# A change to a kernel

A Trainium2 kernel in raw Bass. Each change is traced through the code before it is run; then its result is given, and at the end why.

## The inputs

From the reference program:

~~~python
D_MODEL = 1024
BATCH = 1
SEQ = 512
DEPTH = 2
N_MIXERS = 2
N_GLA = (DEPTH + 1) // 2
N_POOL = DEPTH // 2
EPS = 1e-6
D_FF = 2816
GLA_HEADS = 4
GLA_KD = D_MODEL // 2
GLA_VD = D_MODEL
GLA_DK = GLA_KD // GLA_HEADS
GLA_DV = GLA_VD // GLA_HEADS
GATE_RANK = 16
GATE_TAU = 16.0
CHUNK = 64
POOL_WINDOWS = (2, 4, 8, 16)
POOL_GROUPS = len(POOL_WINDOWS)
POOL_GC = D_MODEL // POOL_GROUPS
MEM_LEN = 256
X_HEADS = 4
X_DH = D_MODEL // X_HEADS
kernel_name = "hybrid_gla_pool_macaron_memxattn"
_drawn_inputs = setup_inputs
def setup_inputs(seed: int = 0) -> dict:
    key = jax.random.key(seed)
    ks = iter(jax.random.split(key, 40))
    def nrm(shape, fan_in):
        return jax.random.normal(next(ks), shape, jnp.float32) * (fan_in ** -0.5)
    def gain(shape):
        return 1.0 + 0.02 * jax.random.normal(next(ks), shape, jnp.float32)
    def small(shape):
        return 0.01 * jax.random.normal(next(ks), shape, jnp.float32)
    D = D_MODEL
    return {
        "x": jax.random.normal(next(ks), (BATCH, SEQ, D), jnp.float32),
        "mem": jax.random.normal(next(ks), (BATCH, MEM_LEN, D), jnp.float32),
        "n_ffn1": gain((DEPTH, D)),
        "ffn1_w_gu": nrm((DEPTH, D, 2 * D_FF), D),
        "ffn1_w_down": nrm((DEPTH, D_FF, D), D_FF),
        "n_mix": gain((DEPTH, D)),
        "gla_w_in": nrm((N_GLA, D, 2 * GLA_KD + 2 * GLA_VD), D),
        "gla_w_g1": nrm((N_GLA, D, GATE_RANK), D),
        "gla_w_g2": nrm((N_GLA, GATE_RANK, GLA_KD), GATE_RANK),
        "gla_b_g": small((N_GLA, GLA_KD)),
        "gla_onorm": gain((N_GLA, GLA_DV)),
        "gla_w_out": nrm((N_GLA, GLA_VD, D), GLA_VD),
        "pool_w": nrm((N_POOL, POOL_GROUPS, POOL_GC, POOL_GC), POOL_GC),
        "pool_b": small((N_POOL, POOL_GROUPS, POOL_GC)),
        "pool_scale": gain((N_POOL, D)),
        "n_xattn": gain((DEPTH, D)),
        "n_mem": gain((DEPTH, D)),
        "x_w_q": nrm((DEPTH, D, D), D),
        "x_w_kv": nrm((DEPTH, D, 2 * D), D),
        "x_w_o": nrm((DEPTH, D, D), D),
        "n_ffn2": gain((DEPTH, D)),
        "ffn2_w_gu": nrm((DEPTH, D, 2 * D_FF), D),
        "ffn2_w_down": nrm((DEPTH, D_FF, D), D_FF),
        "n_final": gain((D,)),
    }
def setup_inputs(seed=0):
    import zlib
    import numpy as np
    out = dict(_drawn_inputs(seed))
    spreads = {}
    factors = {'n_ffn1': 4.032,
     'gla_b_g': 8.0,
     'gla_onorm': 5.109,
     'pool_b': 8.0,
     'pool_scale': 19.359,
     'n_xattn': 8.0,
     'n_mem': 8.0,
     'n_ffn2': 6.351,
     'n_final': 8.442}
    for name, (base, spread) in spreads.items():
        noise = np.random.default_rng([zlib.crc32(name.encode()), seed]).standard_normal(out[name].shape)
        drawn = base * np.exp(spread * noise) if base else spread * noise
        out[name] = __import__('jax').numpy.asarray(drawn.astype(out[name].dtype))
    for name, factor in factors.items():
        out[name] = (out[name] * factor).astype(out[name].dtype)
    return out
~~~

## The kernel

This version passes the check below. Parts that the changes do not touch are left out, as marked.

~~~python
from collections import namedtuple
from contextlib import ExitStack
import concourse.bass as bass
from concourse import mybir
F32 = mybir.dt.float32
F32R = mybir.dt.float32r
I32 = mybir.dt.int32
ALU = mybir.AluOpType
ACT = mybir.ActivationFunctionType
AX_X = mybir.AxisListType.X
P = 128
KB = 1024
def trunk(nc, io, out):
    _, SEQ, D = io.x.shape
    MEM = io.mem.shape[1]
    D_FF = io.ffn1_w_down.shape[1]
    T = SEQ // P
    C = D // P
# ... lines 19 to 23 left out
    TAU = 16.0
# ... lines 25 to 27 left out
    MT = MEM // P
    EPS = 1e-6
    WINDOWS = (2, 4, 8, 16)
    PAD = WINDOWS[-1]
# ... lines 32 to 34 left out
    at, slot_end, slot_rows = {}, [], []
    Place = namedtuple("Place", "slot part out")
    placed = {"parts": 0, "outs": 0}
    def place(name, parts, outs, rows=0):
        at[name] = Place(len(slot_end), placed["parts"], placed["outs"])
        placed["parts"] += parts
        placed["outs"] += outs
        if rows:
            slot_end.append(placed["parts"])
            slot_rows.append(rows)
# ... lines 45 to 63 left out
    def place_gla():
# ... lines 65 to 72 left out
        for pair in range(4):
            place(("OUT", 1, pair), 2, 2, 4)
        place_cross(0)
    def place_rest():
        place_ffn(1)
# ... lines 78 to 85 stand in the diff
        place(("in", m), 1, 0)
    place_ffn(0)
# ... lines 88 to 91 left out
    LAST = 8
    H_BASE = {0: 0, 1: 8, 2: 16, 3: 24, 4: 32, 6: 40, 7: 48}
    ctx = ExitStack()
    with ctx:
# ... lines 96 to 100 left out
        h_hi, h_lo = sb("h_hi", [P, C, SEQ], F32R), sb("h_lo", [P, C, SEQ], F32R)
        raw = sb("raw", [P, 2, C, COLS])
        w_hi, w_lo = sb("w_hi", [P, 2, C, COLS], F32R), sb("w_lo", [P, 2, C, COLS], F32R)
        rms = sb("rms", [P, SEQ])
        rms_tok = sb("rms_tok", [P, T])
# ... lines 106 to 108 left out
        ident, mask = sb("ident", [P, P]), sb("mask", [P, P])
# ... lines 110 to 114 left out
        inv_count = sb("inv_count", [P, 4, PAD])
# ... lines 116 to 128 left out
        def gain(f, c):
            name, layer = (("n_ffn1", 0), ("n_mix", 0), ("n_xattn", 0), ("n_ffn2", 0), ("n_ffn1", 1), ("n_mix", 1),
                           ("n_xattn", 1), ("n_ffn2", 1), ("n_final", 0))[f]
            return col(name, layer * C + c)
        sb("phase", [P, 120])
        def region(name, offset, shape, dt=F32):
            with ExitStack() as e:
                if offset:
                    e.enter_context(nc.sbuf_tensor(f"below_{name}", [P, offset // 4], F32))
                return e.enter_context(nc.sbuf_tensor(name, shape, dt))
# ... lines 139 to 148 left out
        S = region("S", 52 * KB, [P, 2, DV])
# ... lines 150 to 162 left out
        am_hi, am_lo = region("am_hi", 84 * KB, [P, T, P], F32R), region("am_lo", 86 * KB, [P, T, P], F32R)
        e = region("e", 88 * KB, [P, 2, SEQ])
        gate = (t, region("gate_odd", 92 * KB, [P, 2, SEQ]))
        mem_tok = (region("mem_tok0", 20 * KB, [P, MT, D]), region("mem_tok1", 88 * KB, [P, MT, D]))
        p_tok = region("p_tok", 0, [P, HEADS, T, MEM])
        pT_hi, pT_lo = region("pT_hi", 16 * KB, [P, MT, SEQ], F32R), region("pT_lo", 20 * KB, [P, MT, SEQ], F32R)
        xv_hi, xv_lo = region("xv_hi", 40 * KB, [P, MT, D], F32R), region("xv_lo", 48 * KB, [P, MT, D], F32R)
        m_hi, m_lo = region("m_hi", 28 * KB, [P, C, MEM], F32R), region("m_lo", 72 * KB, [P, C, MEM], F32R)
        mem_norm = ((m_hi, m_lo), (h_hi, h_lo))
        pT_odd_hi = region("pT_odd_hi", 24 * KB, [P, MT, SEQ], F32R)
        pT_odd_lo = region("pT_odd_lo", 36 * KB, [P, MT, SEQ], F32R)
        xk_hi, xk_lo = region("xk_hi", 56 * KB, [P, C, MEM], F32R), region("xk_lo", 64 * KB, [P, C, MEM], F32R)
# ... lines 175 to 185 stand in the diff
                cols_done cols_ready
                w_hi_ready w_lo_ready part_done evacuated x_ready h_hi_ready h_ready sq_ready sq_added
                norm_summed norm_root norm_ready tok_root rms_spread silu_done mid_hi_ready mid_ready
# ... lines 189 to 192 left out
                s_lo_ready v_hi_ready r_silu o_squared o_summed o_root o_rms o_spread o_scaled o_hi_ready o_lo_ready
                mem_loaded mem_squared mem_root mem_rms_ready mem_scaled mem_transposed m_hi_ready
# ... lines 195 to 204 stand in the diff
        first_w_loaded = [sem(f"first_w_loaded{r}") for r in range(3)]
        block = ctx.enter_context(nc.Block())
# ... lines 207 to 209 left out
        def x_final(f, m):
            if f in X_OUT:
                return sig.evacuated, at[X_OUT[f]].out + m + 1
            return sig.x_ready, C * X_COUNTED.index(f) + m + 1
        RMS_FEEDS = (0, 1, 3, 4, 5, 7)
        SUM_FEEDS = (3, 4, 7)
        SPREAD_FEEDS = (0, 1, 5)
        TOK_FEEDS = (0, 1, 2, 5, 6, LAST)
        UPDATE_ORDER = (0, 2, 1, 3, 4, 6, 5)
        UPDATES_BEFORE = (2, 4, 4, 4, 6, 7, 7)
# ... lines 220 to 225 stand in the diff
            return nc.tensor.matmul(out_ap, left[1], right[0], start=False, stop=last)
        @block.sync
        def _(sp):
# ... lines 229 to 232 left out
            def load(w, split_before, nrows, src):
                if split_before is not None:
                    sp.wait_ge(sig.w_lo_ready, split_before)
                sp.dma_start(raw[:, w % 2, 0:nrows, :], src).then_inc(raw_loaded[w % 2], 16)
# ... lines 237 to 242 left out
            def load_ffn(n):
# ... lines 244 to 247 left out
                if n == 0:
                    for r in range(4):
                        load_x(r)
                        part = slice(r * FIRST_ROWS, (r + 1) * FIRST_ROWS)
# ... lines 252 to 259 left out
                with sp.Fori(0, 2) as i:
                    for pair in range(2):
                        for g, (row, nrows) in enumerate(GROUPS):
                            s = 3 * pair + g
                            load(w0 + s, w0 + s - 1 + 6 * i, nrows,
                                 columns(down[layer], row, nrows, i * (2 * COLS) + pair * COLS))
            def load_cross_keys(i):
                for pair in range(4):
# ... lines 268 to 273 stand in the diff
                    load_fixed(("xq", i, pair), io.x_w_q[i], 0, C, pair * COLS)
                if i == 0:
# ... lines 276 to 286 left out
            for pair in range(4):
                load_fixed(("OUT", 1, pair), io.gla_w_out[0], 4, 4, pair * COLS)
            load_cross(0)
            load_ffn(1)
# ... lines 291 to 298 stand in the diff
                tile, half = piece % T, piece // T
# ... lines 300 to 304 left out
        def _(pool):
            nc.gpsimd.memset(ident[:], 0.0).then_inc(sig.consts_ready, 1)
# ... lines 307 to 311 left out
            nc.gpsimd.affine_select(out=ident[:], in_=ident[:], compare_op=ALU.not_equal, fill=1.0, base=0,
                                    pattern=[[-1, P]], channel_multiplier=1).then_inc(sig.identity_ready, 1)
            nc.gpsimd.affine_select(out=mask[:], in_=mask[:], compare_op=ALU.is_ge, fill=0.0, base=0,
# ... lines 315 to 353 stand in the diff
                    if m == 0:
                        if f > 1:
                            pool.wait_ge(sig.norm_summed, f - 1)
                        if f == 2:
                            pool.wait_ge(sig.at_lo_ready, HEADS)
                        nc.gpsimd.tensor_copy(acc[:], sq[:, 0, :]).then_inc(sig.sq_added, 1)
                    else:
                        pool.wait_ge(sig.sq_added, C * (f - 1) + m)
                        nc.gpsimd.tensor_tensor(acc[:], acc[:], sq[:, m % 2, :], ALU.add).then_inc(sig.sq_added, 1)
# ... lines 363 to 367 left out
            pool.wait_ge(sig.part_done, at["Q0"].part)
            pool.dma_start(g1[:], io.gla_w_g1[0].rearrange("(k p) r -> p k r", p=P)).then_inc(sig.gates_loaded, 16)
            pool.dma_start(g2[:], io.gla_w_g2[0]).then_inc(sig.gates_loaded, 16)
# ... lines 371 to 377 left out
            pool.dma_start(mem_tok[0][:], io.mem[0].rearrange("(t p) d -> p t d", p=P)).then_inc(sig.mem_loaded, 16)
            for f in (2, 3):
# ... lines 380 to 388 stand in the diff
        def _(pe):
            def chunk_bank(o):
                if o >= 4:
                    pe.wait_ge(sig.evacuated, o - 3)
                return o % 4
            def weights(s, kk, c):
                cs = slice(c * P, (c + 1) * P)
                return w_hi[:, s, kk, cs], w_lo[:, s, kk, cs]
            def project(name, right, nrows=C, k0=0, feed=None, n=SEQ, middle=None, new=None):
                w = at[name].slot
                pe.wait_ge(sig.w_lo_ready, w + 1)
# ... lines 400 to 421 left out
            def project_rows(name, left, tiles, middle=None):
                w = at[name].slot
                pe.wait_ge(sig.w_lo_ready, w + 1)
                for tt in range(tiles):
                    bank = chunk_bank(at[name].out + tt)
                    ts = slice(tt * P, (tt + 1) * P)
                    for kk in range(C):
                        last = three_products(ps[:, bank, 0:COLS], (left[0][:, kk, ts], left[1][:, kk, ts]),
                                              (w_hi[:, w % 2, kk, :], w_lo[:, w % 2, kk, :]), kk == 0, kk == C - 1)
                    last.then_inc(sig.part_done, 1)
                    if middle is not None and tt == 1:
                        middle()
# ... lines 434 to 619 left out
            def cross_keys(i, pairs):
                for pair in pairs:
                    project(("xk", i, pair), mem_norm[i], n=MEM, new=(sig.m_lo_ready, C * i) if pair == 0 else None)
# ... lines 623 to 698 left out
            def project_cross_out(i, pair):
                name = ("xo", i, pair)
                w = at[name].slot
                pe.wait_ge(sig.w_lo_ready, w + 1)
                for c in range(2):
                    bank = chunk_bank(at[name].out + c)
                    for kk in range(C):
                        if pair == 0 and c == 0 and kk % 2 == 0:
                            pe.wait_ge(sig.evacuated, at[("pv", i, kk // 2)].out + 2)
# ... lines 708 to 713 stand in the diff
            pe.wait_ge(sig.g_lo_ready, 1)
            for kk in range(C):
                last = three_products(ps[0:RANK, 6, :], (g1_hi[:, kk, :], g1_lo[:, kk, :]),
                                      (h_hi[:, kk, :], h_lo[:, kk, :]), kk == 0, kk == C - 1)
# ... lines 718 to 722 left out
            pe.wait_ge(sig.norm_ready, 2)
            pe.wait_ge(sig.tok_ready, TOK_FEEDS.index(1) + 1)
# ... lines 725 to 765 left out
            cross(0)
            ffn(1)
# ... lines 768 to 789 stand in the diff
                tile, half = piece % T, piece // T
# ... lines 791 to 804 left out
        def _(act):
            def hi_part(out_ap, in_ap, **kw):
                return nc.scalar.activation(out_ap, in_ap, ACT.Copy, **kw)
            def split_hi(s, loaded, done, nrows):
                act.wait_ge(raw_loaded[s], loaded)
                if done is not None:
                    act.wait_ge(sig.part_done, done)
                hi_part(w_hi[:, s, 0:nrows, :], raw[:, s, 0:nrows, :]).then_inc(sig.w_hi_ready, 1)
            def split_next(w):
                if w + 2 < SLOTS:
                    split_hi(w % 2, 16 * ((w + 2) // 2 + 1), slot_end[w], slot_rows[w + 2])
            def feed(f, m):
                act.wait_ge(*x_final(f, m))
                if f in H_BASE:
                    hi_part(h_hi[:, m, :], x[:, m, :], scale=gain(f, m)).then_inc(sig.h_hi_ready, 1)
                if C * (f - 1) + m >= 2:
                    act.wait_ge(sig.sq_added, C * (f - 1) + m - 1)
                nc.scalar.activation(sq[:, m % 2, :], x[:, m, :], ACT.Square).then_inc(sig.sq_ready, 1)
            def first_root():
                for tt in range(T):
                    if tt >= 2:
                        act.wait_ge(sig.tok_squared, tt - 1)
                    nc.scalar.activation((t, sq)[tt % 2][:].rearrange("p a b -> p (a b)"), x_tok[:, tt, :], ACT.Square,
                                         scale=float(D) ** -0.5, accum_out=rms_tok[:, tt:tt + 1])\
                      .then_inc(sig.tok_squared, 1)
                act.wait_ge(sig.tok_squared, T)
                nc.scalar.activation(rms_tok[:], rms_tok[:], ACT.Sqrt, bias=eps[:]).then_inc(sig.tok_root, 1)
            def norm_roots(f):
                act.wait_ge(sig.norm_summed, f)
                if f in SUM_FEEDS:
                    nc.scalar.activation(rms[:], ps[:, 4, :], ACT.Sqrt, bias=eps[:]).then_inc(sig.norm_root, 1)
# ... lines 836 to 839 left out
            def ffn(n, between=None):
# ... lines 841 to 846 left out
                with act.Fori(0, FC // 2) as j:
# ... lines 848 to 851 left out
                    for c in range(2):
                        act.wait_ge(sig.evacuated, o0 + c + 3 + 4 * j)
                        hi_part(mid_hi[:, 2 * j + c, :], t[:, c, :]).then_inc(sig.mid_hi_ready, 1)
# ... lines 855 to 860 stand in the diff
                    for g in range(len(GROUPS)):
                        if g == len(GROUPS) - 1:
                            for m in (2 * pair, 2 * pair + 1):
                                feed(FEED_AFTER[n], m)
                        split_next(at[("down", n, pair, g)].slot)
            def part(name, c):
                act.wait_ge(sig.part_done, at[name].part + c + 1)
# ... lines 868 to 893 left out
            def entering_q(h):
# ... lines 895 to 897 left out
                nc.scalar.activation(decay[:], b[:, h, :].rearrange("p (n c) -> p n c", c=CH)[:, :, CH - 1], ACT.Exp,
                                     scale=1.0 / TAU).then_inc(sig.decay_ready, 1)
# ... lines 900 to 928 left out
            def memory_scale(i):
                act.wait_ge(sig.mem_loaded, 16 * (i + 1))
                junk = (e, t)[i]
                for mt in range(MT):
                    if mt:
                        act.wait_ge(sig.mem_squared, MT * i + mt)
                    nc.scalar.activation(junk[:].rearrange("p a b -> p (a b)"), mem_tok[i][:, mt, :], ACT.Square,
                                         scale=float(D) ** -0.5, accum_out=mem_rms[:, mt:mt + 1])\
# ... lines 937 to 940 left out
                for mt in range(MT):
                    nc.scalar.activation(mem_tok[i][:, mt, :], mem_tok[i][:, mt, :], ACT.Copy,
                                         scale=mem_rms[:, mt:mt + 1]).then_inc(sig.mem_scaled, 1)
            def memory(i):
                for c in range(C):
                    act.wait_ge(sig.mem_transposed, C * i + c // 2 * 2 + 2)
                    hi_part(mem_norm[i][0][:, c, 0:MEM], ps[:, 4 + c // 2, (c % 2) * MEM:(c % 2 + 1) * MEM],
                            scale=col("n_mem", i * C + c)).then_inc(sig.m_hi_ready, 1)
            def cross_keys(i, pairs):
                for pair in pairs:
                    for c in range(2):
                        bank = part(("xk", i, pair), c)
                        hi_part(xk_hi[:, 2 * pair + c, :], ps[:, bank, 0:MEM]).then_inc(sig.xk_hi_ready, 1)
                    split_next(at[("xk", i, pair)].slot)
            def pool_output(m):
                o = at["pool"].out + m
                act.wait_ge(sig.evacuated, o)
                act.wait_ge(sig.part_done, at["pool"].part + m + 1)
                if m >= 2:
# ... lines 960 to 973 stand in the diff
                for tt in range(T):
                    nc.scalar.activation(p_tok[:, h, tt, :],
                                         ps[:, 4 + 2 * (h % 2) + tt // 2, (tt % 2) * MEM:(tt % 2 + 1) * MEM],
                                         ACT.Exp, bias=sbias[:, tt:tt + 1], scale=rms_tok[:, tt:tt + 1],
                                         accum_out=ssum[:, tt:tt + 1]).then_inc(sig.exp_done, 1)
            def p_split(i, h):
                n = HEADS * i + h
                act.wait_ge(sig.p_transposed, n + 1)
                if h >= 2:
                    act.wait_ge(sig.part_done, at[("pv", i, h - 2)].part + 2)
                hi_part(probs_T[h % 2][0][:], ps[:, 4 + 2 * (h % 2):6 + 2 * (h % 2), :])\
                    .then_inc(sig.pT_hi_ready, 1)
            def cross_values(i, h):
                for mt in range(MT):
                    bank = part(("xv", i, h), mt)
                    hi_part(xv_hi[:, mt, h * DH:(h + 1) * DH], ps[:, bank, 0:COLS]).then_inc(sig.xv_hi_ready, 1)
                split_next(at[("xv", i, h)].slot)
            def cross_outputs(i, h):
                for c in range(2):
                    bank = part(("pv", i, h), c)
                    hi_part(xo_hi[:, 2 * h + c, :], ps[:, bank, :]).then_inc(sig.xo_hi_ready, 1)
# ... lines 995 to 1130 left out
            ffn(1)
            memory_scale(1)
# ... lines 1133 to 1157 stand in the diff
            for piece in range(1, 2 * T, 2):
                tile, half = piece % T, piece // T
                act.wait_ge(sig.y_transposed, piece + 1)
                act.wait_ge(sig.tok_ready, len(TOK_FEEDS))
                nc.scalar.activation(y_tok[:, tile, half * 512:(half + 1) * 512], ps[:, OUT_BANK[piece], :], ACT.Copy,
                                     scale=rms_tok[:, tile:tile + 1]).then_inc(sig.y_out_by_act, 1)
# ... lines 1164 to 1167 left out
        def _(dve):
            def lo_part(out_ap, value, hi):
                return nc.vector.tensor_tensor(out_ap, value, hi.bitcast(F32), ALU.subtract)
            def scaled_lo_part(out_ap, value, scale, hi):
                return nc.vector.scalar_tensor_tensor(out_ap, value, scale, hi.bitcast(F32), ALU.mult, ALU.subtract)
# ... lines 1173 to 1176 left out
            def split_next(w):
                if w + 2 < SLOTS:
                    split_lo(w % 2, w + 3, slot_rows[w + 2])
            def part(name, c):
                dve.wait_ge(sig.part_done, at[name].part + c + 1)
                return (at[name].out + c) % 4
            def feed(f, m):
                if f == LAST:
                    dve.wait_ge(sig.sq_ready, C * (f - 1) + m + 1)
                    dve.wait_ge(*x_final(f, m))
                    nc.vector.tensor_scalar_mul(x[:, m, :], x[:, m, :], gain(f, m)).then_inc(sig.y_ready, 1)
                elif f in H_BASE:
                    dve.wait_ge(sig.h_hi_ready, H_BASE[f] + m + 1)
                    scaled_lo_part(h_lo[:, m, :], x[:, m, :], gain(f, m), h_hi[:, m, :]).then_inc(sig.h_ready, 1)
# ... lines 1191 to 1212 left out
            def ffn(n, between=None):
# ... lines 1214 to 1218 left out
                with dve.Fori(0, FC // 2) as j:
                    for c in range(2):
                        dve.wait_ge(sig.part_done, p0 + c + 1 + 4 * j)
# ... lines 1222 to 1224 left out
                    for c in range(2):
                        dve.wait_ge(sig.part_done, p0 + c + 3 + 4 * j)
# ... lines 1227 to 1229 left out
                    for c in range(2):
                        dve.wait_ge(sig.mid_hi_ready, FC * n + c + 1 + 2 * j)
                        lo_part(mid_lo[:, 2 * j + c, :], t[:, c, :], mid_hi[:, 2 * j + c, :]).then_inc(sig.mid_ready, 1)
                    split_lo((w0 + 1) % 2, w0 + 4 + 2 * j, C)
# ... lines 1234 to 1239 stand in the diff
                        if g == len(GROUPS) - 1:
                            for c in range(2):
                                m, o = 2 * pair + c, at[name].out + c
                                bank = part(name, c)
                                nc.vector.scalar_tensor_tensor(t[:, c, :], ps[:, bank, :], 0.5, rms[:], ALU.mult,
                                                               ALU.mult).then_inc(sig.evacuated, 1)
# ... lines 1246 to 1250 left out
            def plain_residual(name, f, m):
                bank = part(name, m % 2)
                nc.vector.tensor_tensor(x[:, m, :], ps[:, bank, :], x[:, m, :], ALU.add).then_inc(sig.evacuated, 1)
# ... lines 1254 to 1390 left out
            def cross_keys(i, pairs):
                for pair in pairs:
                    for c in range(2):
                        kk = 2 * pair + c
                        evacuate_split(("xk", i, pair), c, MEM, sig.xk_hi_ready, C * i + kk + 1, xk_lo[:, kk, :],
                                       xk_hi[:, kk, :])
                    split_next(at[("xk", i, pair)].slot)
# ... lines 1398 to 1414 left out
            def p_split(i, h):
                n = HEADS * i + h
                dve.wait_ge(sig.pT_hi_ready, n + 1)
                lo_part(probs_T[h % 2][1][:], ps[:, 4 + 2 * (h % 2):6 + 2 * (h % 2), :], probs_T[h % 2][0][:])\
                    .then_inc(sig.pT_lo_ready, 1)
            def cross_values(i, h):
                vs = slice(h * DH, (h + 1) * DH)
                for mt in range(MT):
                    evacuate_split(("xv", i, h), mt, COLS, sig.xv_hi_ready, MT * (HEADS * i + h) + mt + 1,
                                   xv_lo[:, mt, vs], xv_hi[:, mt, vs])
                split_next(at[("xv", i, h)].slot)
            def cross_outputs(i, h):
                for c in range(2):
                    evacuate_split(("pv", i, h), c, SEQ, sig.xo_hi_ready, C * i + 2 * h + c + 1, xo_lo[:, 2 * h + c, :],
                                   xo_hi[:, 2 * h + c, :])
# ... lines 1430 to 1485 left out
            def windows(g):
                w = WINDOWS[g]
                buf = g % 2
                steps = []
                step = 1
# ... lines 1491 to 1493 left out
                src = up[:, 2 * g:2 * g + 2, :]
                for n, step in enumerate(steps):
                    dst = sums[:, (buf + len(steps) - 1 - n) % 2]
# ... lines 1497 to 1502 left out
                    src = dst
            def pooled_mean(g):
                w, src = WINDOWS[g], means[g]
                head, body = slice(PAD, 2 * PAD), slice(2 * PAD, PAD + SEQ)
# ... lines 1507 to 1515 left out
                nc.vector.scalar_tensor_tensor(src[:, :, body], src[:, :, body], 1.0 / w, up[:, 2 * g:2 * g + 2, body],
                                               ALU.mult, ALU.subtract).then_inc(sig.mean_ready, 1)
# ... lines 1518 to 1529 stand in the diff
            def all_columns():
# ... lines 1531 to 1534 left out
                nc.vector.tensor_tensor(pool_shift[:], cols[:, first_b:first_b + C],
                                        cols[:, first_scale:first_scale + C],
                                        ALU.mult).then_inc(sig.shift_ready, 1)
# ... lines 1538 to 1540 left out
            for m in range(C):
                dve.wait_ge(sig.h_hi_ready, m + 1)
# ... lines 1543 to 1637 left out
            nc.vector.tensor_tensor_scan(inv_count[:, 3, :], inv_count[:, 0, :], inv_count[:, 0, :], 0.0, ALU.mult,
                                         ALU.add).then_inc(sig.counts_ready, 1)
# ... lines 1640 to 1644 left out
            nc.vector.reciprocal(inv_count[:], inv_count[:]).then_inc(sig.counts_ready, 1)
# ... lines 1646 to 1648 left out
            nc.vector.memset(up[:, :, 0:PAD], 0.0).then_inc(sig.pads_zeroed, 1)
            for buf in range(2):
# ... lines 1651 to 1658 stand in the diff
                nc.vector.scalar_tensor_tensor(up[:, m, PAD:], x[:, m, :], gain(5, m), rms[:], ALU.mult, ALU.mult)\
                  .then_inc(sig.up_ready, 1)
            dve.wait_ge(sig.up_ready, 4)
            window_count = [0]
# ... lines 1663 to 1683 stand in the diff
            for piece in range(0, 2 * T, 2):
                tile, half = piece % T, piece // T
                dve.wait_ge(sig.y_transposed, piece + 1)
                nc.vector.tensor_scalar_mul(y_tok[:, tile, half * 512:(half + 1) * 512], ps[:, OUT_BANK[piece], :],
                                            rms_tok[:, tile:tile + 1]).then_inc(sig.y_out_by_dve, 1)
def kernel(**inputs):
# ... lines 1690 to 1693 left out
    arrays, io = {}, {}
    for name, value in inputs.items():
        array = np.ascontiguousarray(value)
        arrays[f"in_{name}"] = array
        io[name] = nc.dram_tensor(f"in_{name}", array.shape, mybir.dt.from_np(array.dtype), kind="ExternalInput").ap()
# ... lines 1699 to 1703 left out
~~~

## The check

Each version is built for the chip and then run in the instruction-level simulator with its race detector on. The run must end, and the outputs must be finite and agree with the reference within bounds. A version can fail by a data race, a semaphore race, a deadlock, NaN or inf, wrong values, a read of memory that it has not written, or a refusal by the build. The simulator fills memory that was never written with NaN and refuses most reads of bytes that still belong to an earlier tile. The race detector takes semaphore waits and drains, with what follows from them, as order. Queue order serves between TensorE's matmuls and transposes, except in the row-tile case below; on another engine it does not order a compute instruction's write after an earlier compute instruction's read, whatever the distance. It also counts as data races, when nothing orders them, two engines on one PSUM bank and 32-partition quadrant, reads included; two matmuls from different row tiles of one tiling mode into one bank and quadrant; and two Pool instructions in which different Q7 cores both read or both write the same 16 partitions, the cores being counted from each operand's start partition. A wait on an engine's compute instruction covers its earlier compute instructions. Most reads of SBUF or PSUM bytes last written under another tensor's name are refused, padding included.

## Change 1, to the kernel above

~~~diff
--- before.py
+++ after.py
@@ -78,8 +78,9 @@
         place_ffn(2)
         place_cross_keys(1)
         for h in range(4):
+            if h == 2:
+                place("pool", 8, 8, C)
             place(("xv", 1, h), 2, 2, C)
-        place("pool", 8, 8, C)
         place_cross(1)
         place_ffn(3)
     for m in range(C):
@@ -175,11 +176,17 @@
         xq_hi, xq_lo = region("xq_hi", 80 * KB, [P, 4, SEQ], F32R), region("xq_lo", 88 * KB, [P, 4, SEQ], F32R)
         xo_hi, xo_lo = region("xo_hi", 56 * KB, [P, C, SEQ], F32R), region("xo_lo", 80 * KB, [P, C, SEQ], F32R)
         probs_T = ((pT_hi, pT_lo), (pT_odd_hi, pT_odd_lo))
-        up = region("up", 0, [P, C, PAD + SEQ])
-        sums = region("sums", 17 * KB, [P, 2, 2, PAD + SEQ])
-        sums_last = region("sums_last", 26 * KB, [P, 3, 2, PAD + SEQ])
-        means = (sums[:, 0], sums[:, 1], sums_last[:, 0], sums_last[:, 2])
-        p_hi, p_lo = region("p_hi", 72 * KB, [P, 6, SEQ], F32R), region("p_lo", 84 * KB, [P, 6, SEQ], F32R)
+        up = region("up", 0, [P, 4, PAD + SEQ])
+        sums = region("sums", 8 * KB + 512, [P, 2, 2, PAD + SEQ])
+        means = (sums[:, 0], sums[:, 1])
+        p_hi, p_lo = region("p_hi", 72 * KB, [P, 4, SEQ], F32R), region("p_lo", 80 * KB, [P, 4, SEQ], F32R)
+        BAND = P + PAD
+        xt_hi, xt_lo = region("xt_hi", 17 * KB, [P, 2, T, 2 * P], F32R), region("xt_lo", 25 * KB, [P, 2, T, 2 * P], F32R)
+        pt_hi, pt_lo = region("pt_hi", 17 * KB, [P, 4, SEQ], F32R), region("pt_lo", 25 * KB, [P, 4, SEQ], F32R)
+        band = region("band", 88 * KB, [P, 2, 2, BAND])
+        first_hi = region("first_hi", 90 * KB + 512, [P, 2, SEQ], F32R)
+        later_hi = region("later_hi", 94 * KB + 512, [P, 2, BAND], F32R)
+        first_lo = region("first_lo", 95 * KB + 768, [P, 2, PAD], F32R)
         y_tok = region("y_tok", 0, [P, T, D])
         ps = ctx.enter_context(nc.psum_tensor("ps", [P, 8, 512], F32))
         names = """first_loaded first_cols_done vec_loaded gates_loaded identity_ready consts_ready mask_ready
@@ -195,10 +202,11 @@
                 m_lo_ready xk_hi_ready xv_hi_ready xq_hi_ready scores_done max_ready neg_max_ready exp_done
                 sum_inverted p_ready p_transposed pT_hi_ready pT_lo_ready xo_hi_ready
                 pads_zeroed counts_ready shift_ready up_ready window_ready mean_ready
-                up_gained last_up last_window last_mean p_hi_ready p_lo_ready
+                p_hi_ready p_lo_ready
                 y_ready y_transposed y_out_by_dve y_out_by_act stored
                 tok_inverse tok_ready
-                first_w_hi first_w_lo x_in_act x_in_dve tok_squared"""
+                band_step band_hi_ready band_lo_ready xt_transposed xt_hi_ready xt_lo_ready
+                band_done pt_hi_ready pt_lo_ready first_w_hi first_w_lo x_in_act x_in_dve tok_squared"""
         sig = namedtuple("Semaphores", names)(*[sem(name) for name in names.split()])
         raw_loaded = [sem("raw_loaded_even"), sem("raw_loaded_odd")]
         x_loaded = [sem(f"x_loaded{g}") for g in range(4)]
@@ -220,6 +228,8 @@
         OUT_BANK = (4, 6, 7, 0, 1, 2, 3, 4)
         IN_BANK = (4, 5, 6, 2, 3, 4, 5, 6)
         FIRST_ROWS = 2
+        TOKENS_BANK = (6, 7, 5, 6)
+        BAND_BANK = (7, 4, 5, 6)
         def three_products(out_ap, left, right, first, last):
             nc.tensor.matmul(out_ap, left[0], right[0], start=first, stop=False)
             nc.tensor.matmul(out_ap, left[0], right[1], start=False, stop=False)
@@ -268,6 +278,9 @@
                     load_fixed(("xk", i, pair), io.x_w_kv[i], 0, C, pair * COLS)
             def load_cross_values(i):
                 for h in range(4):
+                    if (i, h) == (1, 2):
+                        w = at["pool"].slot
+                        load(w, w - 1, C, io.pool_w[0].rearrange("g (k p) n -> p (g k) n", p=P))
                     load_fixed(("xv", i, h), io.x_w_kv[i], 0, C, D + h * COLS)
             def load_cross(i):
                 for pair in range(4):
@@ -291,8 +304,6 @@
             load_ffn(2)
             load_cross_keys(1)
             load_cross_values(1)
-            w = at["pool"].slot
-            load(w, w - 1, C, io.pool_w[0].rearrange("g (k p) n -> p (g k) n", p=P))
             load_cross(1)
             load_ffn(3)
             for piece in range(0, 2 * T, 2):
@@ -315,39 +326,30 @@
                                     pattern=[[1, P]], channel_multiplier=-1).then_inc(sig.mask_ready, 1)
             pool.wait_ge(sig.mask_ready, 1)
             nc.gpsimd.memset(mask[0:CH, CH:P], 0.0).then_inc(sig.mask_ready, 1)
-            pad = slice(PAD, PAD + SEQ)
-            def pool_last_groups():
-                nc.gpsimd.memset(sums_last[:, :, :, 0:PAD], 0.0).then_inc(sig.last_window, 1)
-                pool.wait_ge(sig.last_window, 1)
-                pool.wait_ge(sig.norm_ready, RMS_FEEDS.index(5) + 1)
-                pool.wait_ge(sig.pads_zeroed, 3)
+            def bands():
+                pool.wait_ge(sig.mem_transposed, 2 * C)
                 pool.wait_ge(sig.counts_ready, 7)
-                ups, windows = 0, 1
-                for g in (2, 3):
-                    for m in (2 * g, 2 * g + 1):
-                        ups += 1
-                        pool.wait_ge(sig.up_gained, ups)
-                        nc.gpsimd.tensor_tensor(up[:, m, pad], up[:, m, pad], rms[:], ALU.mult).then_inc(sig.last_up, 1)
-                    pool.wait_ge(sig.last_up, ups)
-                    src, step, buf = up[:, 2 * g:2 * g + 2, :], 1, g - 2
-                    while step < WINDOWS[g]:
-                        dst = sums_last[:, buf]
-                        nc.gpsimd.tensor_tensor(dst[:, :, pad], src[:, :, pad], src[:, :, PAD - step:PAD + SEQ - step],
-                                                ALU.add).then_inc(sig.last_window, 1)
-                        windows += 1
-                        pool.wait_ge(sig.last_window, windows)
-                        src, step, buf = dst, 2 * step, g - 2 + (buf - g + 3) % 2
-                    head, body = slice(PAD, 2 * PAD), slice(2 * PAD, PAD + SEQ)
-                    for c in range(2):
-                        nc.gpsimd.tensor_tensor(src[:, c, head], src[:, c, head], inv_count[:, g, :], ALU.mult)\
-                          .then_inc(sig.last_window, 1)
-                    nc.gpsimd.tensor_tensor(src[:, :, body], src[:, :, body],
-                                            inv_count[:, g, PAD - 1:PAD].unsqueeze(1).broadcast_to([P, 2, SEQ - PAD]),
-                                            ALU.mult).then_inc(sig.last_window, 1)
-                    windows += 3
-                    pool.wait_ge(sig.last_window, windows)
-                    nc.gpsimd.tensor_tensor(src[:, :, pad], src[:, :, pad], up[:, 2 * g:2 * g + 2, pad], ALU.subtract)\
-                      .then_inc(sig.last_mean, 1)
+                for g in range(2):
+                    nc.gpsimd.memset(band[:, g, :, :], 1.0 / WINDOWS[2 + g]).then_inc(sig.band_step, 1)
+                pool.wait_ge(sig.band_step, 2)
+                nc.gpsimd.tensor_copy(band[:, :, 0, 0:PAD], inv_count[:, 2:4, :]).then_inc(sig.band_step, 1)
+                pool.wait_ge(sig.band_step, 3)
+                for g in range(2):
+                    for n in range(2):
+                        nc.gpsimd.affine_select(out=band[:, g, n, :], in_=band[:, g, n, :], compare_op=ALU.is_ge,
+                                                fill=0.0, base=0, pattern=[[1, BAND]], channel_multiplier=-1)\
+                          .then_inc(sig.band_step, 1)
+                pool.wait_ge(sig.band_step, 7)
+                for g in range(2):
+                    for n in range(2):
+                        nc.gpsimd.affine_select(out=band[:, g, n, :], in_=band[:, g, n, :], compare_op=ALU.is_ge,
+                                                fill=0.0, base=WINDOWS[2 + g] - 1, pattern=[[-1, BAND]],
+                                                channel_multiplier=1).then_inc(sig.band_step, 1)
+                pool.wait_ge(sig.band_step, 11)
+                for g in range(2):
+                    for n in range(2):
+                        nc.gpsimd.tensor_tensor(band[:, g, n, 0:P], band[:, g, n, 0:P], ident[:], ALU.subtract)\
+                          .then_inc(sig.band_step, 1)
             def add_squares(f):
                 for m in range(C - 1 if f == LAST else C):
                     pool.wait_ge(sig.sq_ready, C * (f - 1) + m + 1)
@@ -380,9 +382,9 @@
                 add_squares(f)
             pool.wait_ge(sig.part_done, at[("gu", 1, 0)].part)
             pool.dma_start(mem_tok[1][:], io.mem[0].rearrange("(t p) d -> p t d", p=P)).then_inc(sig.mem_loaded, 16)
-            for f in (4, 5):
-                add_squares(f)
-            pool_last_groups()
+            add_squares(4)
+            bands()
+            add_squares(5)
             for f in (6, 7, 8):
                 add_squares(f)
         @block.tensor
@@ -708,6 +710,49 @@
                         last = three_products(ps[:, bank, :], weights(w % 2, kk, c), (xo_hi[:, kk, :], xo_lo[:, kk, :]),
                                               kk == 0, kk == C - 1)
                     last.then_inc(sig.part_done, 1)
+            def transpose_tokens(tt):
+                bank = TOKENS_BANK[tt]
+                if tt == 2:
+                    pe.wait_ge(sig.tok_ready, TOK_FEEDS.index(5) + 1)
+                if tt == 3:
+                    pe.wait_ge(sig.xt_lo_ready, 1)
+                for n in range(4):
+                    last = nc.tensor.transpose(ps[:, bank, n * P:(n + 1) * P], x[:, 4 + n, tt * P:(tt + 1) * P], ident[:])
+                last.then_inc(sig.xt_transposed, 1)
+            def window_means(m):
+                g, bank, ms = m // 2 - 2, BAND_BANK[m - 4], slice((m % 2) * P, (m % 2 + 1) * P)
+                pe.wait_ge(sig.band_lo_ready, 1)
+                pe.wait_ge(sig.xt_lo_ready, T)
+                if m == 5:
+                    pe.wait_ge(sig.norm_ready, RMS_FEEDS.index(5) + 1)
+                for tt in range(T):
+                    hi, lo = xt_hi[:, g, tt, ms], xt_lo[:, g, tt, ms]
+                    n = min(BAND, SEQ - tt * P)
+                    to = ps[:, bank, tt * P:tt * P + n]
+                    if tt == 0:
+                        nc.tensor.matmul(ps[:, bank, :], hi, first_hi[:, g, :], start=True, stop=False)
+                        nc.tensor.matmul(to, lo, first_hi[:, g, 0:BAND], start=False, stop=False)
+                        nc.tensor.matmul(ps[:, bank, 0:PAD], hi, first_lo[:, g, :], start=False, stop=False)
+                    else:
+                        nc.tensor.matmul(to, hi, later_hi[:, g, 0:n], start=False, stop=False)
+                        last = nc.tensor.matmul(to, lo, later_hi[:, g, 0:n], start=False, stop=tt == T - 1)
+                last.then_inc(sig.band_done, 1)
+            def project_pool():
+                w = at["pool"].slot
+                pe.wait_ge(sig.w_lo_ready, w + 1)
+                for g in range(4):
+                    if g < 2:
+                        pe.wait_ge(sig.p_lo_ready, g + 1)
+                    else:
+                        pe.wait_ge(sig.pt_lo_ready, 2 * g - 2)
+                    hi, lo = ((p_hi, p_lo), (pt_hi, pt_lo))[g // 2]
+                    for c in range(2):
+                        bank = chunk_bank(at["pool"].out + 2 * g + c)
+                        for kk in range(2):
+                            at_p = 2 * (g % 2) + kk
+                            last = three_products(ps[:, bank, :], weights(w % 2, 2 * g + kk, c),
+                                                  (hi[:, at_p, :], lo[:, at_p, :]), kk == 0, kk == 1)
+                        last.then_inc(sig.part_done, 1)
             ffn(0, between=transpose_vectors)
             hh, oo = (h_hi, h_lo), (o_hi, o_lo)
             project("Q0", hh, feed=1)
@@ -768,22 +813,23 @@
             ffn(2, between=lambda: transpose_memory(1))
             cross_keys(1, (0,))
             norm(5)
+            transpose_tokens(0)
+            transpose_tokens(1)
             cross_keys(1, (1,))
             spread_rms(5)
-            cross_keys(1, (2, 3))
-            for h in range(4):
-                project_rows(("xv", 1, h), mem_norm[1], MT)
-            w = at["pool"].slot
-            pe.wait_ge(sig.w_lo_ready, w + 1)
-            for g in range(4):
-                pe.wait_ge(sig.p_lo_ready, g + 1)
-                for c in range(2):
-                    bank = chunk_bank(at["pool"].out + 2 * g + c)
-                    for kk in range(2):
-                        last = three_products(ps[:, bank, :], weights(w % 2, 2 * g + kk, c),
-                                              (p_hi[:, 2 * (g % 3) + kk, :], p_lo[:, 2 * (g % 3) + kk, :]),
-                                              kk == 0, kk == 1)
-                    last.then_inc(sig.part_done, 1)
+            transpose_tokens(2)
+            transpose_tokens(3)
+            cross_keys(1, (2,))
+            window_means(4)
+            window_means(5)
+            cross_keys(1, (3,))
+            window_means(6)
+            window_means(7)
+            project_rows(("xv", 1, 0), mem_norm[1], MT)
+            project_rows(("xv", 1, 1), mem_norm[1], MT)
+            project_pool()
+            project_rows(("xv", 1, 2), mem_norm[1], MT)
+            project_rows(("xv", 1, 3), mem_norm[1], MT)
             cross(1)
             ffn(3)
             for piece in range(2 * T):
@@ -855,6 +901,8 @@
                     split_hi((w0 + 1) % 2, j * 16 + 16 * ((w0 + 3) // 2 + 1), p0 + 4 + 4 * j, C)
                 if between is not None:
                     between()
+                if n == 2:
+                    band_split()
                 if n == 3:
                     nc.scalar.activation(idle[:], eps[:], ACT.Sqrt)
                 for pair in range(C // 2):
@@ -960,14 +1008,23 @@
                     act.wait_ge(sig.x_ready, C * X_COUNTED.index(6) + m - 1)
                 nc.scalar.activation(t[:, m % 2, :], ps[:, o % 4, :], ACT.Identity, bias=pool_shift[:, m:m + 1],
                                      scale=col("pool_scale", m)).then_inc(sig.evacuated, 1)
+            def band_split():
+                act.wait_ge(sig.band_step, 15)
+                hi_part(later_hi[:], band[:, :, 1, :]).then_inc(sig.band_hi_ready, 1)
+                hi_part(first_hi[:, :, 0:BAND], band[:, :, 0, :]).then_inc(sig.band_hi_ready, 1)
+                hi_part(first_hi[:, :, BAND:], band[:, :, 0, BAND - 1:BAND].broadcast_to([P, 2, SEQ - BAND]))\
+                    .then_inc(sig.band_hi_ready, 1)
+            def tokens(tt):
+                act.wait_ge(sig.xt_transposed, tt + 1)
+                act.wait_ge(sig.tok_ready, TOK_FEEDS.index(5) + 1)
+                hi_part(xt_hi[:, :, tt, :], ps[:, TOKENS_BANK[tt], :].rearrange("p (g c) -> p g c", g=2),
+                        scale=rms_tok[:, tt:tt + 1]).then_inc(sig.xt_hi_ready, 1)
+            def window_means(m):
+                act.wait_ge(sig.band_done, m // 2 * 2 - 2)
+                hi_part(pt_hi[:, m - 4, :], ps[:, BAND_BANK[m - 4], :], scale=gain(5, m)).then_inc(sig.pt_hi_ready, 1)
             def pooled(g):
-                if g < 2:
-                    act.wait_ge(sig.mean_ready, g + 1)
-                else:
-                    act.wait_ge(sig.last_mean, g - 1)
-                    act.wait_ge(sig.part_done, at["pool"].part + 2)
-                hi_part(p_hi[:, 2 * (g % 3):2 * (g % 3) + 2, :], means[g][:, :, PAD:PAD + SEQ])\
-                    .then_inc(sig.p_hi_ready, 1)
+                act.wait_ge(sig.mean_ready, g + 1)
+                hi_part(p_hi[:, 2 * g:2 * g + 2, :], means[g][:, :, PAD:PAD + SEQ]).then_inc(sig.p_hi_ready, 1)
             def softmax(i, h):
                 n = HEADS * i + h
                 act.wait_ge(sig.neg_max_ready, n + 1)
@@ -1133,25 +1190,33 @@
             ffn(2, between=lambda: memory(1))
             cross_keys(1, (0,))
             norm_roots(5)
-            for m in range(4, C):
-                hi_part(up[:, m, PAD:], x[:, m, :], scale=gain(5, m)).then_inc(sig.up_gained, 1)
-            cross_keys(1, (1, 2))
+            tokens(0)
+            tokens(1)
+            cross_keys(1, (1,))
+            tokens(2)
+            tokens(3)
+            cross_keys(1, (2,))
+            window_means(4)
+            window_means(5)
             pooled(0)
             cross_keys(1, (3,))
+            window_means(6)
+            window_means(7)
             cross_values(1, 0)
             pooled(1)
-            for h in range(1, 4):
-                cross_values(1, h)
-            pooled(2)
+            cross_values(1, 1)
             act.wait_ge(sig.shift_ready, 1)
-            pool_output(0)
-            for m in range(C):
-                if m + 1 < C:
-                    pool_output(m + 1)
-                if m == 0:
-                    pooled(3)
-                feed(6, m)
+            for m in range(0, C, 2):
+                pool_output(m)
+                pool_output(m + 1)
+                feed(6, m // 2)
             split_next(at["pool"].slot)
+            feed(6, 4)
+            cross_values(1, 2)
+            feed(6, 5)
+            feed(6, 6)
+            cross_values(1, 3)
+            feed(6, 7)
             cross(1)
             ffn(3)
             norm_roots(LAST)
@@ -1234,6 +1299,8 @@
                     dve.wait_ge(sig.mid_ready, FC * n + 2 + 2 * j)
                 if between is not None:
                     between()
+                if n == 2:
+                    band_split()
                 for pair in range(C // 2):
                     for g in range(len(GROUPS)):
                         name = ("down", n, pair, g)
@@ -1518,12 +1585,20 @@
                 pooled_lo(g)
             def pooled_lo(g):
                 dve.wait_ge(sig.p_hi_ready, g + 1)
-                if g < 2:
-                    dve.wait_ge(sig.mean_ready, g + 1)
-                else:
-                    dve.wait_ge(sig.last_mean, g - 1)
-                gs = slice(2 * (g % 3), 2 * (g % 3) + 2)
+                dve.wait_ge(sig.mean_ready, g + 1)
+                gs = slice(2 * g, 2 * g + 2)
                 lo_part(p_lo[:, gs, :], means[g][:, :, PAD:], p_hi[:, gs, :]).then_inc(sig.p_lo_ready, 1)
+            def band_split():
+                dve.wait_ge(sig.band_hi_ready, 2)
+                lo_part(first_lo[:], band[:, :, 0, 0:PAD], first_hi[:, :, 0:PAD]).then_inc(sig.band_lo_ready, 1)
+            def tokens(tt):
+                dve.wait_ge(sig.xt_hi_ready, tt + 1)
+                scaled_lo_part(xt_lo[:, :, tt, :], ps[:, TOKENS_BANK[tt], :].rearrange("p (g c) -> p g c", g=2),
+                               rms_tok[:, tt:tt + 1], xt_hi[:, :, tt, :]).then_inc(sig.xt_lo_ready, 1)
+            def window_means(m):
+                dve.wait_ge(sig.pt_hi_ready, m - 3)
+                scaled_lo_part(pt_lo[:, m - 4, :], ps[:, BAND_BANK[m - 4], :], gain(5, m), pt_hi[:, m - 4, :])\
+                    .then_inc(sig.pt_lo_ready, 1)
             def pool_output(m):
                 dve.wait_ge(sig.evacuated, at["pool"].out + m + 1)
                 nc.vector.tensor_tensor(x[:, m, :], x[:, m, :], t[:, m % 2, :], ALU.add).then_inc(sig.x_ready, 1)
@@ -1651,8 +1726,12 @@
                 nc.vector.memset(sums[:, buf, :, 0:PAD], 0.0).then_inc(sig.pads_zeroed, 1)
             cross_keys(1, (0,))
             norm_inverses(5)
+            tokens(0)
+            tokens(1)
             cross_keys(1, (1,))
             spread_rms(5)
+            tokens(2)
+            tokens(3)
             dve.wait_ge(sig.counts_ready, 7)
             dve.wait_ge(sig.pads_zeroed, 3)
             for m in range(4):
@@ -1663,21 +1742,26 @@
             cross_keys(1, (2,))
             windows(0)
             pooled_mean(0)
+            window_means(4)
+            window_means(5)
             cross_keys(1, (3,))
             windows(1)
+            window_means(6)
+            window_means(7)
             cross_values(1, 0)
             pooled_mean(1)
-            for h in range(1, 4):
-                cross_values(1, h)
-            pooled_lo(2)
+            cross_values(1, 1)
             for m in range(C):
                 pool_output(m)
-                if m == 1:
-                    pooled_lo(3)
-                if m >= 1:
-                    feed(6, m - 1)
-            feed(6, C - 1)
+                if m % 2 == 1:
+                    feed(6, m // 2)
             split_next(at["pool"].slot)
+            feed(6, 4)
+            cross_values(1, 2)
+            feed(6, 5)
+            feed(6, 6)
+            cross_values(1, 3)
+            feed(6, 7)
             cross(1)
             ffn(3)
             norm_inverses(LAST)
~~~

### Trace

1. The diff, in order.
- Slots: `pool` (8 outs) moves between `xv 1,1` and `xv 1,2`.
- Regions: `up`, `sums`, `p_hi/lo` shrink. New are `xt_*`, `pt_*`, `band`, `first_*`, `later_hi`.
- Semaphores: `last_up`, `last_window`, `last_mean` and `up_gained` go. `band_*`, `xt_*`, `pt_*` come.
- `TOKENS_BANK`, `BAND_BANK` name PSUM banks 4 to 7.
- Sync loads the pool weights before `xv 1,2`.
- Pool: `pool_last_groups` gives way to `bands()`, placed before `add_squares(5)`.
- PE: `transpose_tokens`, `window_means`, `project_pool`, with the last placed before `xv 1,2`.
- ACT and DVE: `band_split`, `tokens`, `window_means`; pool outputs and `feed(6, ·)` move ahead of `cross_values(1, 2)` and `(1, 3)`.

2. Weight slots. With xv0 = a, the order is xv0 a, xv1 a+1, pool a+2, xv2 a+3, xv3 a+4. `split_next(a)` handles pool, `split_next(a+1)` handles xv2, and `split_next(pool)` handles xv3. Sync issues the loads in that same order, with `load(w, w - 1, ...)`. The counts agree.

3. Space in the phase area. `band` is 2·2·144·4 = 2304 B from 88 KB, ending at 90.25 KB. `first_hi` is 4096 B from 90.5 to 94.5 KB. `later_hi` is 1152 B, ending at 95.625 KB. `first_lo` is 128 B from 95.75 KB. `up` is 4·528·4 = 8448 B, ending at 8.25 KB; `sums` runs from 8.5 to 16.75 KB. `xt_hi` runs 17 to 25 KB and `xt_lo` 25 to 33 KB. Nothing live together overlaps except `xt` with `pt`, taken in step 5.

4. Are the bands built over live bytes? `mem_tok[1]` fills 88 to 96 KB. Pool waits `mem_transposed` 2·C = 16, which ends its reads. ACT waits `band_step` 15: 2 memsets, 1 copy, 4, 4 and 4 make 15. `band_hi_ready` 2 covers both the `later_hi` write and the first 144 columns of `first_hi`. The third ACT write, the `first_hi` tail, needs to precede PE. DVE's `band_lo_ready` does not cover it, but PE also waits `xt_lo_ready` 4, which follows `xt_hi_ready` 4, a later ACT instruction. That wait covers the tail.

5. Does `pt_hi` destroy `xt_hi` still needed? `pt_hi[:, 0:2]` is 17 to 21 KB, equal to `xt_hi[:, 0]`, whose readers are m = 4, 5. ACT waits `band_done >= 4 // 2 * 2 - 2 = 2`. For m = 6, 7 it waits 4, covering `xt_hi[:, 1]`. The low parts follow `pt_hi_ready` m-3. This closes.

6. PSUM banks. Tokens 0 to 3 use 6, 7, 5, 6; the reuse of 6 waits `xt_lo_ready` 1, which follows both readers of tile 0. Means use 7, 4, 5, 6 after `xt_lo_ready` 4. Bank 4 waits `norm_ready`. The `start=True` matmul covers 512 columns, and later ones add inside it at columns up to 272, 400 and 512. The TensorE operands are F32R on both sides, apart from the F32 transpose pair.

7. Pool projection. Groups 0 and 1 wait `p_lo_ready` 1 and 2; groups 2 and 3 wait `pt_lo_ready` 2 and 4. `at_p` gives 0 to 3 in each buffer, so indexing is in range. Group 3 reads `pt_hi[:, 2:4]`, matching m = 6, 7.

8. What do the moved xv projections read? PE now runs `project_pool()` and then `project_rows(("xv", 1, 2), mem_norm[1], MT)`. `mem_norm = ((m_hi, m_lo), (h_hi, h_lo))`, so for layer 1 the memory lies in `h_hi[:, c, 0:256]` and `h_lo`. `project_rows` reads `left[0][:, kk, ts]` for all eight kk and columns 0 to 255. The question is who writes `h_hi` meanwhile.

9. ACT's new loop does `pool_output(m)`, `pool_output(m + 1)`, `feed(6, m // 2)`. `H_BASE` contains 6, so the feed runs `hi_part(h_hi[:, m, :], x[:, m, :], scale=gain(f, m))` over all 512 columns; DVE does the same to `h_lo`. The trips:
- m = 0: outputs 0, 1, then `h_hi[:, 0]` is overwritten.
- m = 2: outputs 2, 3, then `h_hi[:, 1]`.
- m = 4: outputs 4, 5, then `h_hi[:, 2]`.
- m = 6: outputs 6, 7, then `h_hi[:, 3]`; after that `feed(6, 4)`.

All precede `cross_values(1, 2)` in ACT's program. Previously every xv projection stood before the pool projection on PE, so pool's `part_done` protected the memory; that protection is lost for xv 2 and 3.

10. Is there a wait that orders those writes against PE's reads? `feed` waits only `x_final(6, m)`, which is a count of `x_ready`, and `sq_added`. Neither depends on xv 2. PE's side for xv 2, tile 0: `w_lo_ready` a+4 is met by the split in `cross_values(1, 1)`. `chunk_bank(pool.out + 8)` waits `evacuated >= pool.out + 5`, that is, pool output 4 done. That covers ACT's feeds of columns 0 and 1, because they precede output 4. It does not cover `feed(6, 2)`, issued after output 5, nor 3 or 4. So ACT's write of `h_hi[:, 2, :]` and PE's read of `h_hi[:, 2, 0:128]` have no order either way. Tile 1 waits `pool.out + 6`, still before `feed(6, 2)`.

11. `feed(6, 4)` is just as loose against xv 2. `feed(6, 5)` and `feed(6, 6)` come after ACT has waited xv 2's `part_done`, but xv 3 still reads those rows, and `feed(6, 5)` has no wait tied to xv 3. DVE's `h_lo` writes have the same gap.

12. Even without a race, xv 2 would multiply rows 0 and 1 of the feed's activations instead of the memory: `feed(6, 0)` and `feed(6, 1)` are ordered before its reads. Heads 2 and 3 of the values would be wrong but finite.

13. Weighing. The new bands, token transposes and bank reuses close. Lines before DVE's `inv_count` are left out, so the `counts_ready` ordering with `ffn(2)` cannot be confirmed; nothing printed contradicts it. The fault is the reuse of `h_hi/h_lo` while xv 1,2 and 1,3 still need them. Part of it is an ordered overwrite giving wrong values, part is unordered writes on every schedule. With the race detector on, the unordered ACT write against the PE read should be reported ahead of the output comparison.

Verdict before the run: it fails with a data race (chance of passing: 3 in 100).

### Result

The version failed with a data race.

~~~text
RaceCondition: Single-core race (core 0)
READ(h_lo) without proper synchronization with prior op WRITE(h_lo) which is DVE instruction #785, but this READ is only synchronized with DVE instructions through #783.
Prior Instruction I-9745 : DVE TensorScalarPtr wait:S[h_hi_ready]>=42 out=[dt.float32r@h_lo_set+512:[[4096, 128], [1, 512]]] in=[dt.float32@x_set+512:[[4096, 128], [1, 512]], dt.float32@cols_set+41:[[110, 128], [1, 1]], dt.float32@h_hi_set+512:[[4096, 128], [1, 512]]] op0=AluOpType.mult reverse0=False op1=AluOpType.subtract reverse1=False apply_transpose=False is_tensor_scalar_addr=False is_scalar_tensor_tensor=True is_tensor_tensor_scan=False negate_second_output=False  update:S[h_ready]++1
Current Instruction I-5664 :  PE Matmult out=[dt.float32@ps_set:[[4096, 128], [1, 256]]] in=[dt.float32r@w_hi_set+2304:[[4096, 128], [1, 256]], dt.float32r@h_lo_set+512:[[4096, 128], [1, 128]]] start_tensor_calc=False stop_tensor_calc=False tile_size=(128, 128) tile_position=(0, 0) 
  F
~~~

## Trying a fix

Steps 9 to 11 found it: DVE #785 is `feed(6, 1)` (`h_hi_ready` 42 = 40 + 2) writing `h_lo` row 1; I-5664 is an `xv` matmul reading it, ordered only through #783. A repair must put both engines' feeds after `cross_values(1, 3)`.

~~~diff
--- before.py
+++ after.py
@@ -1207,15 +1207,11 @@
             cross_values(1, 1)
             act.wait_ge(sig.shift_ready, 1)
-            for m in range(0, C, 2):
+            for m in range(C):
                 pool_output(m)
-                pool_output(m + 1)
-                feed(6, m // 2)
             split_next(at["pool"].slot)
-            feed(6, 4)
             cross_values(1, 2)
-            feed(6, 5)
-            feed(6, 6)
             cross_values(1, 3)
-            feed(6, 7)
+            for m in range(C):
+                feed(6, m)
             cross(1)
             ffn(3)
@@ -1754,13 +1750,9 @@
             for m in range(C):
                 pool_output(m)
-                if m % 2 == 1:
-                    feed(6, m // 2)
             split_next(at["pool"].slot)
-            feed(6, 4)
             cross_values(1, 2)
-            feed(6, 5)
-            feed(6, 6)
             cross_values(1, 3)
-            feed(6, 7)
+            for m in range(C):
+                feed(6, m)
             cross(1)
             ffn(3)
~~~

ACT's `cross_values(1, 3)` waits for the last `xv` matmul, so every `h_hi` write follows the memory reads; DVE's `h_lo` writes follow through `h_hi_ready`. The pool projection stays before `xv 1,2`. No semaphore total changes, and no `xv` step needs a feed, so no deadlock is expected. The left-out parts of `cross(1)` and the accuracy of the window means, both beyond the first failure, are the remaining risk. Chance of passing: 87 in 100.

The patched version passed the check.

The patched version passed the check; it was not run on a chip. It cures the fault: both engines now write `h_hi` and `h_lo` after the last memory read. "must put both engines' feeds" is too strong: with the memory left where it is, only those writes had to wait. ACT's squares, which leave both tensors alone, are held behind `xv` 3 as well, which the fault did not call for. The early pool projection stays.

## Why change 1 failed

The deciding rule, from the check's text: between two engines, order comes only from semaphore waits and drains, with what follows from them. Before the change, the pool matmuls followed every xv projection on PE, so their `part_done` gated the feeds. A chip would be harmed too: the Trainium skill's "The Big Picture" says engines synchronize only through semaphores, and `h_hi` rows 0 and 1 are overwritten before `xv` 2 on every schedule.

The trace in hindsight. The forecast of a data race was right; steps 8 to 11 decided it.

Step 1 is false in two places, neither of which decided the forecast. `sums` does not shrink: it keeps its shape and only moves. Not every `feed(6, ·)` moves ahead of both `cross_values(1, 2)` and `(1, 3)`: 5 and 6 stand between the two, and 7 stands after both.

Step 12 is false in "`feed(6, 0)` and `feed(6, 1)` are ordered before its reads": that holds for both `h_hi` writes and for `h_lo` row 0. The `h_lo` row 1 write is unordered, since pool output 4 covers DVE only through output 2.

Step 13 expected "the unordered ACT write against the PE read"; the message names a DVE write.

The wrong values of step 12 were not seen on their own, as the race stopped the check; the patched version shows neither fault. The `counts_ready` doubt of step 13 rested on unprinted lines, and the patched version passed with that ordering untouched.

To carry over. When a projection is moved past the stage that frees its input buffer, list the later writers of that buffer on each engine separately, and check that a semaphore chain leads from the projection's last read to each one.
